# A change to a kernel

A Trainium2 kernel in Tile. Each change is traced through the code before it is run; then its result is given, and at the end why.

## The inputs

From the reference program:

~~~python
D_MODEL = 2048
BATCH = 1
SEQ = 256
DEPTH = 2
N_MIXERS = 2
N_FOX = (DEPTH + 1) // 2
N_SWA = DEPTH // 2
Q_BLOCK = 128
FOX_HEADS = 16
FOX_HEAD_DIM = D_MODEL // FOX_HEADS
FOX_WIDTH = FOX_HEADS * FOX_HEAD_DIM
SWA_HEAD_DIM = 64
SWA_Q_HEADS = D_MODEL // SWA_HEAD_DIM
SWA_KV_HEADS = SWA_Q_HEADS // 8
SWA_GROUP = SWA_Q_HEADS // SWA_KV_HEADS
SWA_WINDOW = 128
ROPE_THETA = 500000.0
ROPE_DIM = SWA_HEAD_DIM // 4
D_FF = 5632
CONV_WIDTH = 3
DEEPNORM_ALPHA = (2.0 * DEPTH) ** 0.25
DEEPNORM_BETA = (8.0 * DEPTH) ** -0.25
LN_EPS = 1e-5
ADA_SCALE = 0.2
MAX_POS_OFFSET = 4096
kernel_name = "hybrid_fox_swa_sink_convffn_deepnorm_adaln"
_drawn_inputs = setup_inputs
def setup_inputs(seed: int = 0) -> dict:
    key = jax.random.key(seed)
    ks = jax.random.split(key, 20)
    f32 = jnp.float32
    n = lambda k, shape, s: (jax.random.normal(k, shape, f32) * s)
    D = D_MODEL
    x = n(ks[0], (BATCH, SEQ, D), 1.0)
    c = n(ks[1], (BATCH, D), 1.0)
    offset = jax.random.randint(ks[2], (BATCH, 1), 0, MAX_POS_OFFSET, dtype=jnp.int32)
    positions = (offset + jnp.arange(SEQ, dtype=jnp.int32)[None, :]).astype(jnp.int32)
    fox_w_in = n(ks[3], (N_FOX, D, 3 * FOX_WIDTH + FOX_HEADS), D ** -0.5)
    fox_b_f = n(ks[4], (N_FOX, FOX_HEADS), 0.1)
    fox_w_o = n(ks[5], (N_FOX, FOX_WIDTH, D), FOX_WIDTH ** -0.5 * DEEPNORM_BETA)
    swa_w_in = n(ks[6], (N_SWA, D, (SWA_Q_HEADS + 2 * SWA_KV_HEADS) * SWA_HEAD_DIM), D ** -0.5)
    swa_sinks = n(ks[7], (N_SWA, SWA_Q_HEADS), 0.5)
    swa_w_o = n(ks[8], (N_SWA, SWA_Q_HEADS * SWA_HEAD_DIM, D), (SWA_Q_HEADS * SWA_HEAD_DIM) ** -0.5 * DEEPNORM_BETA)
    ada_w = n(ks[9], (DEPTH, D, 6 * D), ADA_SCALE * D ** -0.5)
    ada_b = n(ks[10], (DEPTH, 6 * D), 0.02)
    ffn_w_up = n(ks[11], (DEPTH, D, 2 * D_FF), D ** -0.5)
    ffn_conv_w = n(ks[12], (DEPTH, CONV_WIDTH, 2 * D_FF), CONV_WIDTH ** -0.5)
    ffn_conv_b = n(ks[13], (DEPTH, 2 * D_FF), 0.02)
    ffn_w_down = n(ks[14], (DEPTH, D_FF, D), D_FF ** -0.5 * DEEPNORM_BETA)
    ln_mix_g = 1.0 + n(ks[15], (DEPTH, D), 0.02)
    ln_mix_b = n(ks[16], (DEPTH, D), 0.02)
    ln_ffn_g = 1.0 + n(ks[17], (DEPTH, D), 0.02)
    ln_ffn_b = n(ks[18], (DEPTH, D), 0.02)
    return {"x": x, "c": c, "positions": positions,
            "fox_w_in": fox_w_in, "fox_b_f": fox_b_f, "fox_w_o": fox_w_o,
            "swa_w_in": swa_w_in, "swa_sinks": swa_sinks, "swa_w_o": swa_w_o,
            "ada_w": ada_w, "ada_b": ada_b,
            "ffn_w_up": ffn_w_up, "ffn_conv_w": ffn_conv_w, "ffn_conv_b": ffn_conv_b, "ffn_w_down": ffn_w_down,
            "ln_mix_g": ln_mix_g, "ln_mix_b": ln_mix_b, "ln_ffn_g": ln_ffn_g, "ln_ffn_b": ln_ffn_b}
def setup_inputs(seed=0):
    import zlib
    import numpy as np
    out = dict(_drawn_inputs(seed))
    spreads = {}
    factors = {'fox_b_f': 6.275, 'swa_sinks': 8.0, 'ada_b': 2.834, 'ffn_conv_b': 6.378}
    for name, (base, spread) in spreads.items():
        noise = np.random.default_rng([zlib.crc32(name.encode()), seed]).standard_normal(out[name].shape)
        drawn = base * np.exp(spread * noise) if base else spread * noise
        out[name] = __import__('jax').numpy.asarray(drawn.astype(out[name].dtype))
    for name, factor in factors.items():
        out[name] = (out[name] * factor).astype(out[name].dtype)
    return out
~~~

## The kernel

This version passes the check below. Parts that the changes do not touch are left out, as marked.

~~~python
import math
from contextlib import ExitStack
import numpy as np
import concourse.bass as bass
import concourse.tile as tile
from concourse import mybir
from concourse._compat import with_exitstack
F32 = mybir.dt.float32
F32R = mybir.dt.float32r
I32 = mybir.dt.int32
AF = mybir.ActivationFunctionType
ALU = mybir.AluOpType
AX = mybir.AxisListType
P = 128
D = 2048
S = 256
NT = S // P
KC = D // P
DEPTH = 2
FH = 16
FW = 2048
SQ = 32
SKV = 4
SG = SQ // SKV
DH2 = 64
DFF = 5632
CW = 3
ALPHA = (2.0 * DEPTH) ** 0.25
EPS = 1e-5
ROPE_DIM = 16
ROPE_THETA = 500000.0
NEG = -1.0e30
WB = 512
UK = 4
@with_exitstack
def hybrid_trunk(ctx: ExitStack, tc: tile.TileContext, a: dict, out: bass.AP):
    nc = tc.nc
    f32 = lambda t: t.bitcast(F32)
    cst = ctx.enter_context(tc.tile_pool(name="cst", bufs=1))
    wp = ctx.enter_context(tc.tile_pool(name="wp", bufs=5))
    hl = ctx.enter_context(tc.tile_pool(name="hl", bufs=4))
    gp = ctx.enter_context(tc.tile_pool(name="gp", bufs=21))
    tp = ctx.enter_context(tc.tile_pool(name="tp", bufs=4))
    sp = ctx.enter_context(tc.tile_pool(name="sp", bufs=4))
    psp = ctx.enter_context(tc.tile_pool(name="psp", bufs=8, space=bass.MemoryType.PSUM))
    def wtile(name="w"):
        return wp.tile([P, UK, WB], F32, tag="w", name=name)
    def gtile(name="g"):
        return gp.tile([P, 2, S], F32R, tag="g", name=name)
    def ttile(name="t"):
        return tp.tile([P, 2 * S], F32, tag="t", name=name)
    def bank(name="sm"):
        return psp.tile([P, 512], F32, tag="ps", name=name)
    def w_banks():
        return [bank("ws").rearrange("p (a s) -> p a s", a=2) for _ in range(2)]
    def x_banks():
        return [bank("xs") for _ in range(NT)]
    def mm(o, lhsT, rhs, start=False, stop=False, **kw):
        nc.tensor.matmul(o, lhsT, rhs, start=start, stop=stop, **kw)
    def split(h, l, src):
        nc.scalar.copy(h, src)
        nc.vector.tensor_tensor(l, src, f32(h), op=ALU.subtract)
    def split_v(h, l, src):
        nc.vector.tensor_copy(h, src)
        nc.vector.tensor_tensor(l, src, f32(h), op=ALU.subtract)
    rows0 = ttile("rows0").rearrange("p (a b) -> p a b", b=P)
    NADA = 6 * KC
# ... lines 68 to 70 left out
    ident = cst.tile([P, P], F32, name="ident")
# ... lines 72 to 74 left out
    identr = cst.tile([P, P], F32R, name="identr")
    nc.vector.tensor_copy(identr, ident)
    ones = cst.tile([P, P], F32, name="ones")
# ... lines 78 to 84 left out
    mask = cst.tile([P, 2, P], F32R, name="mask")
    nc.vector.tensor_copy(mask, m0)
    sel = cst.tile([P, 2, FH], F32, name="sel")
# ... lines 88 to 92 left out
    x = cst.tile([P, NT, D], F32, name="x")
    csil = cst.tile([KC, P], F32, name="csil")
    nc.scalar.activation(csil, rows0[:KC, 0, :], AF.Silu)
    cact = cst.tile([P, KC], F32, name="cact")
# ... lines 97 to 99 left out
    acol = cst.tile([P, DEPTH, NADA], F32, name="acol")
# ... lines 101 to 103 left out
    NF = 2 * DFF // P
    HR = ROPE_DIM // 2
    lcol = cst.tile([P, 4, DEPTH, KC], F32, name="lcol")
    ccol = cst.tile([P, DEPTH, CW + 1, NF], F32, name="ccol")
    sink = cst.tile([P, SQ], F32, name="sink")
    nsink = cst.tile([P, SQ], F32, name="nsink")
    sint = cst.tile([P, NT, HR], F32, name="sint")
    cost = cst.tile([P, NT, HR], F32, name="cost")
# ... lines 112 to 115 left out
        for q, nm in enumerate(("ln_mix_g", "ln_mix_b", "ln_ffn_g", "ln_ffn_b")):
# ... lines 117 to 138 left out
    def rotary():
        nc.sync.dma_start(sink, a["swa_sinks"][0].partition_broadcast(P))
        posr = cst.tile([NT, P], I32, name="posr")
        nc.sync.dma_start(posr, a["positions"].rearrange("b (t p) -> (b t) p", p=P))
        yield
        nc.vector.tensor_scalar_mul(nsink, sink, -1.0)
        posf = cst.tile([NT, P], F32, name="posf")
        nc.vector.tensor_copy(posf, posr)
        yield
        pt = bank()
        nc.tensor.transpose(pt[:, :NT], posf, ident[:NT, :NT])
        yield
        posc = cst.tile([P, NT], F32, name="posc")
        nc.vector.tensor_copy(posc, pt[:, :NT])
        inv = [float(np.float32(ROPE_THETA ** (-2.0 * i / ROPE_DIM))) for i in range(HR)]
        ang = cst.tile([P, NT, HR], F32, name="ang")
        for i in range(HR):
            nc.vector.tensor_scalar_mul(ang[:, :, i], posc, inv[i])
        nturn = cst.tile([P, NT, HR], F32, name="nturn")
        nint = cst.tile([P, NT, HR], I32, name="nint")
        nc.vector.tensor_scalar_mul(nturn, ang, 1.0 / (2.0 * math.pi))
        nc.vector.tensor_copy(nint, nturn)
        nc.vector.tensor_copy(nturn, nint)
        c1 = 6.28125
        c2 = float(np.float32(np.floor((2 * math.pi - c1) * 2 ** 21) / 2 ** 21))
        c3 = 2 * math.pi - c1 - c2
        for cc in (c1, c2, c3):
            nc.vector.scalar_tensor_tensor(ang, nturn, -cc, ang, op0=ALU.mult, op1=ALU.add)
        PI = float(np.nextafter(np.float32(math.pi), np.float32(0)))
        nc.vector.tensor_scalar(ang, ang, PI, -PI, op0=ALU.min, op1=ALU.max)
        nc.vector.scalar_tensor_tensor(nturn, ang, -1.0, ang, op0=ALU.mult, op1=ALU.max)
        nc.vector.tensor_scalar(nturn, nturn, -1.0, 0.5 * math.pi, op0=ALU.mult, op1=ALU.add)
        yield
        nc.scalar.activation(sint, ang, AF.Sin)
        nc.scalar.activation(cost, nturn, AF.Sin)
    feeds, post = [], []
    def defer(gen):
        post.append(gen)
    def run_post():
        for g in list(post):
            if next(g, post) is post:
                post.remove(g)
    def flush():
        while post:
            run_post()
    def halve(w2):
        h = hl.tile([P, 2, WB], F32R, tag="wh", name="wh")
        l = hl.tile([P, 2, WB], F32R, tag="wl", name="wl")
        split(h, l, w2)
        return h, l
    def stream(wsrc, row0, col, ks, use):
        for u in range(0, len(ks), UK):
            kk = ks[u:u + UK]
            r0 = (row0 + kk[0]) * P
            w = wtile()
            nc.sync.dma_start(w[:, :len(kk), :],
                              wsrc[r0:r0 + len(kk) * P, col:col + WB].rearrange("(k p) f -> p k f", p=P))
            for j in range(0, len(kk), 2):
                if feeds:
                    feeds.pop(0)()
                h, l = halve(w[:, j:j + 2, :])
                run_post()
                use(kk[j], h, l)
                tick()
    def x_mm(ps, kc, h, l, stat, last):
        for i in range(2):
            for t in range(NT):
                xh, xl = stat(kc + i, t)
                mm(ps[t], xh, h[:, i, :], start=kc + i == 0)
                mm(ps[t], xh, l[:, i, :])
                mm(ps[t], xl, h[:, i, :], stop=kc + i == last)
    def w_mm(ps, kc, h, l, last=KC - 1):
        for i in range(2):
            for f in range(4):
# ... lines 213 to 216 left out
                mm(o, wl, hH[:, kc + i, :], stop=kc + i == last, skip_group_check=True)
    def x_stationary(wsrc, col, k0, nk, stat):
        ps = x_banks()
        stream(wsrc, k0, col, list(range(nk)), lambda kc, h, l: x_mm(ps, kc, h, l, stat, nk - 1))
        return ps
    def w_stationary(wsrc, col):
        ps = w_banks()
        stream(wsrc, 0, col, list(range(KC)), lambda kc, h, l: w_mm(ps, kc, h, l))
        return ps
    bg = {"wait": [], "run": [], "n": 0, "at": 0, "gap": 1, "lag": 1}
    def later(gens):
        bg["wait"].extend(gens)
    def step():
        bg["n"] += 1
        for e in list(bg["run"]):
            e[1] += 1
            if e[1] % bg["lag"] == 0 and next(e[0], bg) is bg:
                bg["run"].remove(e)
        if bg["wait"] and bg["n"] >= bg["at"]:
            g = bg["wait"].pop(0)
            bg["at"] = bg["n"] + bg["gap"]
            if next(g, bg) is not bg:
                bg["run"].append([g, 0])
    def drain():
        while bg["wait"] or bg["run"]:
            step()
    def tick():
        ada_tick()
        if not feeds:
            step()
    cols = {}
    gates = {}
    ada_list = [(0, 2), (0, 3), (0, 4), (0, 5), (1, 0), (1, 1), (1, 3), (1, 2), (1, 4), (1, 5)]
    ada = {"gen": None, "debt": 0.0, "rate": 0.0, "gate_free": True}
    def ada_vector(l, v):
        acc = cst.tile([P, D], F32, tag="acc", name="acc")
        if v % 3 == 2:
            nc.gpsimd.memset(acc, 0.0)
            nc.sync.dma_start(acc[0:1, :], a["ada_b"][l:l + 1, v * D:(v + 1) * D])
        for k in range(KC):
            w = wp.tile([P, D], F32, tag="w", name="wa")
            nc.sync.dma_start(w, a["ada_w"][l, k * P:(k + 1) * P, v * D:(v + 1) * D])
            if k == 0 and v % 3 != 2:
                nc.vector.tensor_scalar_mul(acc, w, cact[:, 0:1])
            else:
                nc.vector.scalar_tensor_tensor(acc, w, cact[:, k:k + 1], acc, op0=ALU.mult, op1=ALU.add)
            yield
        if v % 3 == 2:
            while not ada["gate_free"]:
                yield
            ada["gate_free"] = False
            g = cst.tile([P, D], F32, tag="gate", name="gate")
            for j in range(D // 512):
# ... lines 270 to 274 left out
        else:
# ... lines 276 to 279 left out
            cv = cst.tile([P, KC], F32, tag=f"cv{v}", name="cv")
# ... lines 281 to 290 left out
    def ada_tick():
        ada["debt"] += ada["rate"]
        while ada["debt"] >= 1.0:
            ada["debt"] -= 1.0
            ada_step()
    def ada_need(l, v):
        while (l, v) not in cols and (l, v) not in gates:
            ada_step()
    hH = cst.tile([P, KC, S], F32R, name="hH")
    hL = cst.tile([P, KC, S], F32R, name="hL")
    def mod_turn(k):
        ps = bank()
# ... lines 303 to 313 left out
    def hstat(kc, t):
        return hH[:, kc, t * P:(t + 1) * P], hL[:, kc, t * P:(t + 1) * P]
    def modulate(G, B, norm):
        def feed(k):
            if k % 4 == 0:
                norm(k // 4)
            mod_pair(G, B, k, mod_turn(k))
        feeds.extend([lambda k=k: feed(k) for k in range(0, KC, 2)])
        for _ in range(2):
            feeds.pop(0)()
    def opening(halves, proj):
        CB = 2 * P
        for v in range(2):
            cols[0, v] = cst.tile([P, KC], F32, tag=f"cv{v}", name="cv")
        def sums(cb, v, acc, ps):
            for hf in range(2):
                w = wp.tile([P, KC // 2, CB], F32, tag="w", name="wo")
                r0 = hf * (D // 2)
                nc.sync.dma_start(w, a["ada_w"][0, r0:r0 + D // 2, v * D + cb * CB:v * D + (cb + 1) * CB]
                                  .rearrange("(k p) f -> p k f", p=P))
                for k in range(KC // 2):
                    kc = hf * (KC // 2) + k
                    if k >= KC // 2 - 1:
                        for j in range(2):
                            c = 2 * v + j
                            mm(ps[:, c:c + 1], w[:, k, j * P:(j + 1) * P], cact[:, kc:kc + 1],
                               start=c == 0 and kc == KC // 2 - 1, skip_group_check=True)
                    elif kc < 2:
                        nc.vector.tensor_scalar_mul(acc[:, v, k % 2, :], w[:, k, :], cact[:, kc:kc + 1])
                    else:
                        nc.vector.scalar_tensor_tensor(acc[:, v, k % 2, :], w[:, k, :], cact[:, kc:kc + 1],
                                                       acc[:, v, k % 2, :], op0=ALU.mult, op1=ALU.add)
        accs = cst.tile([P, D], F32, tag="acc", name="oacc").rearrange("p (c v q f) -> p c v q f", c=2, v=2, q=2)
        for cb in range(D // CB + 1):
# ... lines 348 to 369 left out
    stats = cst.tile([P, NT, D // 512, nc.vector.BN_STATS_DIM], F32, name="stats")
    mhalf = cst.tile([P, 1], F32, name="mhalf")
    nc.gpsimd.memset(mhalf, -0.5)
    def residual(ps, d, gate, last):
        for t in range(NT):
            tmp = ttile()
            nc.vector.tensor_tensor(tmp, ps[t], gate[:, d * 512:(d + 1) * 512], op=ALU.mult)
            xs = x[:, t, d * 512:(d + 1) * 512]
            nc.vector.tensor_tensor(xs, xs, tmp, op=ALU.add)
            if last:
                nc.vector.bn_stats(stats[:, t, d, :], xs)
            yield
    def moments():
        mvs = []
        for t in range(NT):
            mv = sp.tile([P, 2], F32, tag="mv", name="mv")
            nc.vector.bn_aggr(mv, stats[:, t].rearrange("p a b -> p (a b)"))
            rs = sp.tile([P, 1], F32, tag="rs", name="rs")
            nc.gpsimd.tensor_scalar_add(rs, mv[:, 1:2], EPS)
            nc.gpsimd.tensor_tensor(rs, rs, mhalf, op=ALU.pow)
            mvs.append((mv, rs))
        return mvs
    def normaliser():
        mvs = moments()
        def chunk(d):
            for t in range(NT):
                xs = x[:, t, d * 512:(d + 1) * 512]
                nc.vector.tensor_scalar(xs, xs, mvs[t][0][:, 0:1], mvs[t][1], op0=ALU.subtract, op1=ALU.mult)
        return chunk
    def ln_rows(name, l):
        gb = wp.tile([P, D], F32, tag="w", name="lng")
        bb = wp.tile([P, D], F32, tag="w", name="lnb")
        nc.sync.dma_start(gb, a[name + "_g"][l].partition_broadcast(P))
        nc.sync.dma_start(bb, a[name + "_b"][l].partition_broadcast(P))
        return gb, bb
    def affine(name, l):
        gb, bb = ln_rows(name, l)
        yield
        for d in range(D // 512):
            c = slice(d * 512, (d + 1) * 512)
            for t in range(NT):
                nc.vector.scalar_tensor_tensor(x[:, t, c], x[:, t, c], ALPHA, gb[:, c], op0=ALU.mult, op1=ALU.mult)
                nc.vector.scalar_tensor_tensor(x[:, t, c], bb[:, c], ALPHA, x[:, t, c], op0=ALU.mult, op1=ALU.add)
                yield
    def scaled():
        for d in range(D // 512):
            nc.scalar.mul(x[:, :, d * 512:(d + 1) * 512], x[:, :, d * 512:(d + 1) * 512], ALPHA)
            yield
    def merged(l, v, lng, lnb, ll):
        sh, sc = cols[l, v], cols[l, v + 1]
        G = sp.tile([P, KC], F32, tag="G", name="G")
        B = sp.tile([P, KC], F32, tag="B", name="B")
        nc.vector.tensor_tensor(G, sc, lcol[:, lng, ll, :], op=ALU.mult)
        nc.vector.tensor_tensor(B, sc, lcol[:, lnb, ll, :], op=ALU.mult)
        nc.vector.tensor_tensor(B, B, sh, op=ALU.add)
        return G, B
    def probs(S_ps, skc=None, nskc=None):
        regs = ((0, P), (P, 3 * P))
        nm = sp.tile([P, 2], F32, tag="nm", name="nm")
        for r, (b, e) in enumerate(regs):
            nc.vector.tensor_reduce(nm[:, r:r + 1], S_ps[:, b:e], axis=AX.X, op=ALU.max, negate=True)
        if skc is not None:
            nc.vector.tensor_scalar_min(nm, nm, nskc)
        pr = tp.tile([P, 3 * P], F32, tag="pr", bufs=2, name="pr")
        ss = sp.tile([P, 2], F32, tag="ss", name="ss")
        for r, (b, e) in enumerate(regs):
            nc.scalar.activation(pr[:, b:e], S_ps[:, b:e], AF.Exp, bias=nm[:, r:r + 1],
                                 accum_out=ss[:, r:r + 1])
        if skc is not None:
            es = sp.tile([P, 2], F32, tag="es", name="es")
            nc.scalar.activation(es, nm, AF.Exp, bias=skc)
            nc.vector.tensor_tensor(ss, ss, es, op=ALU.add)
        nc.vector.reciprocal(ss, ss)
        for r, (b, e) in enumerate(regs):
            nc.vector.tensor_scalar_mul(pr[:, b:e], pr[:, b:e], ss[:, r:r + 1])
        return pr
    def attend(scores, o_halves, v, sinks=()):
        sps = bank("S")
        scores(sps)
        yield
        pr = probs(sps, *sinks)
        yield
        tps = bank("T")
        for b in range(3):
            nc.tensor.transpose(tps[:, b * P:(b + 1) * P], pr[:, b * P:(b + 1) * P], ident)
        yield
        pT = f32(gtile("pT")).rearrange("p a b -> p (a b)")[:, :3 * P]
        nc.scalar.copy(pT, tps[:, :3 * P])
        yield
        ops = bank("o")
        for b, (d0, s0, s1) in enumerate(((0, 0, 2 * P), (P, 2 * P, 3 * P))):
            mm(ops[:, d0:S], v(b), pT[:, s0:s1], start=b == 0, stop=b == 1, skip_group_check=True)
        yield
        rr, oh, ol = o_halves()
        split(oh, ol, ops[rr, :S])
    def o_tile(kc):
        if kc >= KC - 4:
            return hH[:, kc, :], hL[:, kc, :]
        g = gtile("oT")
        return g[:, 0, :], g[:, 1, :]
    def out_proj(oT, full, w_o, l):
        def stat(kc, t):
            while kc not in full:
                step()
            return oT[kc][0][:, t * P:(t + 1) * P], oT[kc][1][:, t * P:(t + 1) * P]
        ps = {d: x_banks() for d in range(2)}
        def part(d, ks):
            stream(w_o, 0, d * WB, ks, lambda kc, h, l_: x_mm(ps[d], kc, h, l_, stat, KC - 1))
        for ks in (range(0, 8), range(8, 12)):
            for d in range(2):
                part(d, list(ks))
        ada_need(l, 2)
        for d in range(D // WB):
            if d < 2:
                part(d, list(range(12, KC)))
            else:
                ps[d] = x_banks()
                part(d, list(range(KC)))
            defer(residual(ps[d], d, gates[l, 2], True))
        flush()
        ada["gate_free"] = True
    def fox(l, j):
        w_in, w_o = a["fox_w_in"][j], a["fox_w_o"][j]
        scale = float(P) ** -0.5
        A0 = cst.tile([P, S], F32, name="A0")
        Bm = cst.tile([P, S], F32R, name="Bm")
        bfc = cst.tile([P, 1], F32, name="bfc")
        nc.gpsimd.memset(bfc, 0.0)
        for b in range(4):
            nc.sync.dma_start(bfc[32 * b:32 * b + FH, :], a["fox_b_f"][j:j + 1].rearrange("l h -> h l"))
        wf = wp.tile([P, KC, FH], F32, tag="w", name="wf")
# ... lines 501 to 538 left out
        ready = []
        oT, full = {}, set()
        def evac_v(ps, V, then=None):
            for t in range(NT):
                v = f32(gtile("v")).rearrange("p a b -> p (a b)")
                nc.scalar.copy(v, ps[t])
                V.append(v)
                yield
            if then is not None:
                later(then)
        def evac_qk(ps, part, qk):
            for b in range(2):
                th, tl = gtile("qh"), gtile("ql")
                if part == 0:
                    o = ttile().rearrange("p (j s) -> p j s", j=2)
                    nc.scalar.mul(o, ps[b], scale)
                    split_v(th, tl, o)
                else:
                    split(th, tl, ps[b])
                qk.append((th, tl))
                yield
        def head(blk, hh, q, k, V):
            h = blk * 4 + hh
            assert ready
            qh, ql = (i[:, hh % 2, :] for i in q[hh // 2])
            kh, kl = (i[:, hh % 2, :] for i in k[hh // 2])
            A = tp.tile([P, S], F32R, tag="A", bufs=2, name="A")
            nc.vector.tensor_scalar(A, A0, sel[:, 0, h:h + 1], sel[:, 1, h:h + 1],
                                    op0=ALU.mult, op1=ALU.add)
            yield
            def scores(sps):
                for r in range(2):
                    o = sps[:, r * P:(r + 1) * P + r * P]
                    qs = slice(r * P, (r + 1) * P)
                    ks = slice(0, (r + 1) * P)
                    mm(o, A[:, qs], Bm[:, ks], start=True, skip_group_check=True)
                    mm(o, qh[:, qs], kh[:, ks], skip_group_check=True)
                    mm(o, qh[:, qs], kl[:, ks], skip_group_check=True)
                    mm(o, ql[:, qs], kh[:, ks], skip_group_check=True)
                    mm(sps[:, 2 * r * P:(2 * r + 1) * P], identr, mask[:, 1, :], stop=True,
                       skip_group_check=True)
            def o_halves():
                oT[h] = o_tile(h)
                full.add(h)
                return slice(0, P), oT[h][0], oT[h][1]
            hs = slice(hh * P, (hh + 1) * P)
            yield from attend(scores, o_halves, lambda b: V[b][:, hs])
        pq, pk, pv = w_banks(), w_banks(), x_banks()
        def first_halves(k):
            rows = slice(k * P, (k + 2) * P)
            wa, wb = wtile(), wtile()
            ws = (wa[:, 0:2, :], wa[:, 2:4, :], wb[:, 0:2, :])
            for w2, col in zip(ws, (0, FW, 2 * FW)):
                nc.sync.dma_start(w2, w_in[rows, col:col + WB].rearrange("(k p) f -> p k f", p=P))
            return [halve(w2) for w2 in ws]
        def first_block(k, hs):
            w_mm(pq, k, *hs[0])
            w_mm(pk, k, *hs[1])
            x_mm(pv, k, *hs[2], hstat, KC - 1)
        opening(first_halves, first_block)
        later([forget(), columns(), rotary(), scaled()])
        ada["rate"] = 0.55
        for blk in range(4):
            q, k, V = [], [], []
            if blk > 0:
                pq = w_stationary(w_in, blk * WB)
            defer(evac_qk(pq, 0, q))
            if blk > 0:
                pk = w_stationary(w_in, FW + blk * WB)
            defer(evac_qk(pk, 1, k))
            if blk > 0:
                pv = x_stationary(w_in, 2 * FW + blk * WB, 0, KC, hstat)
            defer(evac_v(pv, V, [head(blk, hh, q, k, V) for hh in range(4)]))
        out_proj(oT, full, w_o, l)
    def rope(t, buf, nh):
        t1, t2, t3 = (tp.tile([P, SG, HR], F32, tag=n, bufs=1, name=n)[:, :nh, :] for n in ("r1", "r2", "r3"))
        a1, a2 = buf[:, :, 0:HR], buf[:, :, HR:2 * HR]
        cs = cost[:, t:t + 1, :].broadcast_to([P, nh, HR])
        sn = sint[:, t:t + 1, :].broadcast_to([P, nh, HR])
        nc.vector.tensor_tensor(t1, a1, sn, op=ALU.mult)
        nc.vector.tensor_tensor(t2, a2, sn, op=ALU.mult)
        nc.vector.tensor_tensor(t3, a1, cs, op=ALU.mult)
        nc.vector.tensor_tensor(a2, a2, cs, op=ALU.mult)
        nc.vector.tensor_tensor(a1, t3, t2, op=ALU.subtract)
        nc.vector.tensor_tensor(a2, a2, t1, op=ALU.add)
    def swa(l, j):
        w_in, w_o = a["swa_w_in"][j], a["swa_w_o"][j]
        KOFF = SQ * DH2
        kT = [[gtile("kT") for _ in range(SKV // 2)] for _ in range(2)]
        V = [f32(gtile("V")).rearrange("p a (h u d) -> p (a h) u d", h=2, u=2) for _ in range(NT)]
        oT, full = {}, set()
        def evac_kv(t, ps):
            kv = ttile("kv")
            nc.scalar.copy(kv, ps)
            kk = kv[:, 0:SKV * DH2].rearrange("p (h d) -> p h d", d=DH2)
            vv = kv[:, SKV * DH2:].rearrange("p (h d) -> p h d", d=DH2)
            rope(t, kk, SKV)
            kd = ttile("kd")
            kdv = kd.rearrange("p (h u d) -> p h u d", u=2, d=DH2)
            for dup in range(2):
                nc.scalar.copy(kdv[:, :, dup, :], kk)
            yield
            for dup in range(2):
                nc.scalar.copy(V[t][:, :, dup, :], vv)
            kp = bank("kp")
            for h in range(SKV):
                nc.tensor.transpose(kp[:, h * P:(h + 1) * P], kd[:, h * P:(h + 1) * P], ident)
            kpv = kp.rearrange("p (h s) -> p h s", s=P)
            yield
            for b in range(SKV // 2):
                split(kT[0][b][:, :, t * P:(t + 1) * P], kT[1][b][:, :, t * P:(t + 1) * P],
                      kpv[:, 2 * b:2 * b + 2, :])
        def evac_q(g, ps):
            qs_, qT = [], []
            for t in range(NT):
                qb = ttile("qb")
                nc.scalar.mul(qb, ps[t], DH2 ** -0.5)
                rope(t, qb.rearrange("p (h d) -> p h d", d=DH2), SG)
                qs_.append(qb)
            yield
            qps = []
            for pp in range(2):
                qp = bank("qp")
                for jj in range(2):
                    for t in range(NT):
                        pr = 2 * pp + jj
                        nc.tensor.transpose(qp[:, (2 * jj + t) * P:(2 * jj + t + 1) * P],
                                            qs_[t][:, pr * P:(pr + 1) * P], ident)
                qps.append(qp)
            yield
            for pp in range(2):
                th, tl = gtile("qh"), gtile("ql")
                split(th, tl, qps[pp].rearrange("p (j s) -> p j s", j=2))
                qT.append((th, tl))
            later([head(g, e, qT) for e in range(SG)])
        def head(g, e, qT):
            h = g * SG + e
            pr = e // 2
            qh, ql = (q[:, pr % 2, :] for q in qT[pr // 2])
            rr = slice((e % 2) * DH2, (e % 2 + 1) * DH2)
            kh, kl = (kT[i][g // 2][rr, g % 2, :] for i in range(2))
            def scores(sps):
                for r in range(2):
                    o = sps[:, r * P:(r + 1) * P + r * P]
                    qs = slice(r * P, (r + 1) * P)
                    ks = slice(0, (r + 1) * P)
                    mk = mask[:, 1, :] if r == 0 else mask.rearrange("p a b -> p (a b)")
                    mm(o, identr, mk, start=True, skip_group_check=True)
                    mm(o, qh[rr, qs], kh[:, ks], skip_group_check=True)
                    mm(o, qh[rr, qs], kl[:, ks], skip_group_check=True)
                    mm(o, ql[rr, qs], kh[:, ks], stop=True, skip_group_check=True)
            def o_halves():
                kc = h // 2
                if e % 2 == 0:
                    oT[kc] = o_tile(kc)
                else:
                    full.add(kc)
                return rr, oT[kc][0][rr, :], oT[kc][1][rr, :]
            vd = lambda v: v[:, g].rearrange("p u d -> p (u d)")
            yield from attend(scores, o_halves, lambda b: vd(V[b]),
                              (sink[:, h:h + 1], nsink[:, h:h + 1]))
        ps = x_stationary(w_in, KOFF, 0, KC, hstat)
        for t in range(NT):
            defer(evac_kv(t, ps[t]))
        for g in range(SKV):
            ps = x_stationary(w_in, g * WB, 0, KC, hstat)
            defer(evac_q(g, ps))
        out_proj(oT, full, w_o, l)
    def conv_ffn(l):
        w_up, w_dn = a["ffn_w_up"][l], a["ffn_w_down"][l]
        NB = DFF // WB
        cw = lambda j, f: ccol[:, l, j, f:f + 1]
        def conv(pf, f):
            u = tp.tile([P, S], F32, tag="u", bufs=3, name="u")
            nc.scalar.activation(u, pf, AF.Identity, bias=cw(CW, f), scale=cw(2, f))
            nc.vector.scalar_tensor_tensor(u[:, 1:], pf[:, :S - 1], cw(1, f), u[:, 1:],
                                           op0=ALU.mult, op1=ALU.add)
            nc.vector.scalar_tensor_tensor(u[:, 2:], pf[:, :S - 2], cw(0, f), u[:, 2:],
                                           op0=ALU.mult, op1=ALU.add)
            return u
        def evac(ps, f0, then):
            u = None
            for f in range(5):
                v = conv(ps[f // 2][:, f % 2, :], f0 + f) if f < 4 else None
                if u is not None:
                    then(f - 1, u)
                u = v
                yield
        def silu(sil):
            def f_(f, u):
                nc.scalar.activation(sil[f // 2][:, (f % 2) * S:(f % 2 + 1) * S], u, AF.Silu)
            return f_
        def gated(sil, gT):
            def f_(f, u):
                nc.vector.tensor_tensor(u, u, sil[f // 2][:, (f % 2) * S:(f % 2 + 1) * S], op=ALU.mult)
                g = gtile("gT")
                split(g[:, 0, :], g[:, 1, :], u)
                gT.append(g)
            return f_
        sbs = [(0, 4), (4, 8), (8, NB)]
        for si, (b0, b1) in enumerate(sbs):
            gT = []
            for b in range(b0, b1):
                ps = w_stationary(w_up, b * WB)
                sil = [ttile("sil") for _ in range(2)]
                defer(evac(ps, b * 4, silu(sil)))
                ps = w_stationary(w_up, DFF + b * WB)
                defer(evac(ps, DFF // P + b * 4, gated(sil, gT)))
            def stat(kc, t):
                while kc >= len(gT):
                    run_post()
                return gT[kc][:, 0, t * P:(t + 1) * P], gT[kc][:, 1, t * P:(t + 1) * P]
            if si == 0:
                drain()
            ada_need(l, 5)
            for d in range(D // WB):
                ps = x_stationary(w_dn, d * WB, b0 * 4, (b1 - b0) * 4, stat)
                defer(residual(ps, d, gates[l, 5], si == len(sbs) - 1))
        flush()
        ada["gate_free"] = True
    for l in range(DEPTH):
        if l > 0:
            ada_need(l, 0)
            ada_need(l, 1)
            modulate(*merged(l, 0, 2, 3, l - 1), normaliser())
            later([affine("ln_ffn", l - 1)])
            ada["rate"] = 0.5
            swa(l, l // 2)
        else:
            fox(l, l // 2)
        ada_need(l, 3)
        ada_need(l, 4)
        modulate(*merged(l, 3, 0, 1, l), normaliser())
        later([affine("ln_mix", l)])
        ada["rate"] = (0.27, 0.3)[l]
        conv_ffn(l)
    gb, bb = ln_rows("ln_ffn", DEPTH - 1)
    mvs = moments()
    ov = out[0].rearrange("(t p) d -> p t d", p=P)
    for d in range(D // 512):
        c = slice(d * 512, (d + 1) * 512)
        for t in range(NT):
            mv, rs = mvs[t]
            nc.vector.scalar_tensor_tensor(x[:, t, c], x[:, t, c], mv[:, 0:1], gb[:, c],
                                           op0=ALU.subtract, op1=ALU.mult)
            nc.vector.scalar_tensor_tensor(x[:, t, c], x[:, t, c], rs, bb[:, c], op0=ALU.mult, op1=ALU.add)
        nc.sync.dma_start(ov[:, :, c], x[:, :, c])
_INS = ["x", "c", "positions", "fox_w_in", "fox_b_f", "fox_w_o", "swa_w_in", "swa_sinks", "swa_w_o",
        "ada_w", "ada_b", "ffn_w_up", "ffn_conv_w", "ffn_conv_b", "ffn_w_down",
        "ln_mix_g", "ln_mix_b", "ln_ffn_g", "ln_ffn_b"]
def kernel(**inputs):
# ... lines 790 to 796 left out
    for name in _INS:
        v = _np.ascontiguousarray(inputs[name])
        arrays[f"in_{name}_dram"] = v
        args[name] = nc.dram_tensor(f"in_{name}_dram", v.shape, _mybir.dt.from_np(v.dtype),
                                    kind="ExternalInput").ap()
    out = nc.dram_tensor("out_0_dram", (1, S, D), F32, kind="ExternalOutput").ap()
# ... lines 803 to 807 left out
~~~

## The check

Each version is built for the chip and then run in the instruction-level simulator with its race detector on. The run must end, and the outputs must be finite and agree with the reference within bounds. A version can fail by a data race, a semaphore race, a deadlock, NaN or inf, wrong values, a read of memory that it has not written, or a refusal by the build. The simulator fills memory that was never written with NaN and refuses most reads of bytes that still belong to an earlier tile. Tile gives a tile its slot at its first write; tiles of one tag take their slots in the order in which the code first writes them, while other ready work may be reordered; a deadlock over slots is found when the kernel is built. The race detector takes semaphore waits and drains, with what follows from them, as order. Queue order serves between TensorE's matmuls and transposes, except in the row-tile case below; on another engine it does not order a compute instruction's write after an earlier compute instruction's read, whatever the distance. It also counts as data races, when nothing orders them, two engines on one PSUM bank and 32-partition quadrant, reads included; two matmuls from different row tiles of one tiling mode into one bank and quadrant; and two Pool instructions in which different Q7 cores both read or both write the same 16 partitions, the cores being counted from each operand's start partition. A wait on an engine's compute instruction covers its earlier compute instructions. Most reads of SBUF or PSUM bytes last written under another tensor's name are refused, padding included.

## Change 1, to the kernel above

~~~diff
--- before.py
+++ after.py
@@ -35,16 +35,18 @@
 @with_exitstack
 def hybrid_trunk(ctx: ExitStack, tc: tile.TileContext, a: dict, out: bass.AP):
     nc = tc.nc
+    if []:
+        ctx.enter_context(tc.manual_schedule(engines={getattr(mybir.EngineType, e) for e in []}))
     f32 = lambda t: t.bitcast(F32)
     cst = ctx.enter_context(tc.tile_pool(name="cst", bufs=1))
-    wp = ctx.enter_context(tc.tile_pool(name="wp", bufs=5))
+    wp = ctx.enter_context(tc.tile_pool(name="wp", bufs=10))
     hl = ctx.enter_context(tc.tile_pool(name="hl", bufs=4))
-    gp = ctx.enter_context(tc.tile_pool(name="gp", bufs=21))
+    gp = ctx.enter_context(tc.tile_pool(name="gp", bufs=24))
     tp = ctx.enter_context(tc.tile_pool(name="tp", bufs=4))
     sp = ctx.enter_context(tc.tile_pool(name="sp", bufs=4))
     psp = ctx.enter_context(tc.tile_pool(name="psp", bufs=8, space=bass.MemoryType.PSUM))
     def wtile(name="w"):
-        return wp.tile([P, UK, WB], F32, tag="w", name=name)
+        return wp.tile([P, 2, WB], F32, tag="w", name=name)
     def gtile(name="g"):
         return gp.tile([P, 2, S], F32R, tag="g", name=name)
     def ttile(name="t"):
@@ -57,6 +59,9 @@
         return [bank("xs") for _ in range(NT)]
     def mm(o, lhsT, rhs, start=False, stop=False, **kw):
         nc.tensor.matmul(o, lhsT, rhs, start=start, stop=stop, **kw)
+    def pin(ins, on=True):
+        if on:
+            tc.keep_in_program_order(ins)
     def split(h, l, src):
         nc.scalar.copy(h, src)
         nc.vector.tensor_tensor(l, src, f32(h), op=ALU.subtract)
@@ -171,7 +176,15 @@
         yield
         nc.scalar.activation(sint, ang, AF.Sin)
         nc.scalar.activation(cost, nturn, AF.Sin)
-    feeds, post = [], []
+    feeds, post, work = [], [], []
+    def then(fn):
+        work.append(fn)
+        if len(work) == 1 and not ahead[0]:
+            settle()
+    ahead = [0]
+    def settle(left=0):
+        while work and (ahead[0] > left or not left):
+            work.pop(0)()
     def defer(gen):
         post.append(gen)
     def run_post():
@@ -184,22 +197,25 @@
     def halve(w2):
         h = hl.tile([P, 2, WB], F32R, tag="wh", name="wh")
         l = hl.tile([P, 2, WB], F32R, tag="wl", name="wl")
-        split(h, l, w2)
+        pin(nc.scalar.copy(h, w2), False)
+        pin(nc.vector.tensor_tensor(l, w2, f32(h), op=ALU.subtract), False)
         return h, l
     def stream(wsrc, row0, col, ks, use):
-        for u in range(0, len(ks), UK):
-            kk = ks[u:u + UK]
-            r0 = (row0 + kk[0]) * P
+        for kc in ks[::2]:
+            r0 = (row0 + kc) * P
             w = wtile()
-            nc.sync.dma_start(w[:, :len(kk), :],
-                              wsrc[r0:r0 + len(kk) * P, col:col + WB].rearrange("(k p) f -> p k f", p=P))
-            for j in range(0, len(kk), 2):
-                if feeds:
-                    feeds.pop(0)()
-                h, l = halve(w[:, j:j + 2, :])
+            pin(nc.sync.dma_start(w, wsrc[r0:r0 + 2 * P, col:col + WB].rearrange("(k p) f -> p k f", p=P)), True)
+            if feeds:
+                feeds.pop(0)()
+            h, l = halve(w)
+            def go(kc=kc, h=h, l=l):
+                ahead[0] -= 1
                 run_post()
-                use(kk[j], h, l)
+                use(kc, h, l)
                 tick()
+            ahead[0] += 1
+            work.append(go)
+            settle(2)
     def x_mm(ps, kc, h, l, stat, last):
         for i in range(2):
             for t in range(NT):
@@ -254,13 +270,15 @@
             nc.gpsimd.memset(acc, 0.0)
             nc.sync.dma_start(acc[0:1, :], a["ada_b"][l:l + 1, v * D:(v + 1) * D])
         for k in range(KC):
-            w = wp.tile([P, D], F32, tag="w", name="wa")
-            nc.sync.dma_start(w, a["ada_w"][l, k * P:(k + 1) * P, v * D:(v + 1) * D])
-            if k == 0 and v % 3 != 2:
-                nc.vector.tensor_scalar_mul(acc, w, cact[:, 0:1])
-            else:
-                nc.vector.scalar_tensor_tensor(acc, w, cact[:, k:k + 1], acc, op0=ALU.mult, op1=ALU.add)
-            yield
+            for c in range(0, D, D // 2):
+                w = wtile("wa").rearrange("p a f -> p (a f)")
+                pin(nc.sync.dma_start(w, a["ada_w"][l, k * P:(k + 1) * P, v * D + c:v * D + c + D // 2]), True)
+                ac = acc[:, c:c + D // 2]
+                if k == 0 and v % 3 != 2:
+                    pin(nc.vector.tensor_scalar_mul(ac, w, cact[:, 0:1]), True)
+                else:
+                    pin(nc.vector.scalar_tensor_tensor(ac, w, cact[:, k:k + 1], ac, op0=ALU.mult, op1=ALU.add), True)
+                yield
         if v % 3 == 2:
             while not ada["gate_free"]:
                 yield
@@ -326,18 +344,18 @@
         for v in range(2):
             cols[0, v] = cst.tile([P, KC], F32, tag=f"cv{v}", name="cv")
         def sums(cb, v, acc, ps):
-            for hf in range(2):
-                w = wp.tile([P, KC // 2, CB], F32, tag="w", name="wo")
-                r0 = hf * (D // 2)
-                nc.sync.dma_start(w, a["ada_w"][0, r0:r0 + D // 2, v * D + cb * CB:v * D + (cb + 1) * CB]
+            QK = 1024 // CB
+            for kq in range(0, KC, QK):
+                w = wp.tile([P, QK, CB], F32, tag="w", name="wo")
+                nc.sync.dma_start(w, a["ada_w"][0, kq * P:(kq + QK) * P, v * D + cb * CB:v * D + (cb + 1) * CB]
                                   .rearrange("(k p) f -> p k f", p=P))
-                for k in range(KC // 2):
-                    kc = hf * (KC // 2) + k
-                    if k >= KC // 2 - 1:
+                for k in range(QK):
+                    kc = kq + k
+                    if kc % 8 >= 8 - 1:
                         for j in range(2):
                             c = 2 * v + j
                             mm(ps[:, c:c + 1], w[:, k, j * P:(j + 1) * P], cact[:, kc:kc + 1],
-                               start=c == 0 and kc == KC // 2 - 1, skip_group_check=True)
+                               start=c == 0 and kc == 8 - 1, skip_group_check=True)
                     elif kc < 2:
                         nc.vector.tensor_scalar_mul(acc[:, v, k % 2, :], w[:, k, :], cact[:, kc:kc + 1])
                     else:
@@ -397,10 +415,12 @@
                 nc.vector.tensor_scalar(xs, xs, mvs[t][0][:, 0:1], mvs[t][1], op0=ALU.subtract, op1=ALU.mult)
         return chunk
     def ln_rows(name, l):
-        gb = wp.tile([P, D], F32, tag="w", name="lng")
-        bb = wp.tile([P, D], F32, tag="w", name="lnb")
-        nc.sync.dma_start(gb, a[name + "_g"][l].partition_broadcast(P))
-        nc.sync.dma_start(bb, a[name + "_b"][l].partition_broadcast(P))
+        gb, bb = [], []
+        for c in range(0, D, D // 2):
+            for b, nm in ((gb, "_g"), (bb, "_b")):
+                w = wtile("ln")
+                nc.sync.dma_start(w.rearrange("p a f -> p (a f)"), a[name + nm][l, c:c + D // 2].partition_broadcast(P))
+                b += [w[:, 0, :], w[:, 1, :]]
         return gb, bb
     def affine(name, l):
         gb, bb = ln_rows(name, l)
@@ -408,8 +428,8 @@
         for d in range(D // 512):
             c = slice(d * 512, (d + 1) * 512)
             for t in range(NT):
-                nc.vector.scalar_tensor_tensor(x[:, t, c], x[:, t, c], ALPHA, gb[:, c], op0=ALU.mult, op1=ALU.mult)
-                nc.vector.scalar_tensor_tensor(x[:, t, c], bb[:, c], ALPHA, x[:, t, c], op0=ALU.mult, op1=ALU.add)
+                nc.vector.scalar_tensor_tensor(x[:, t, c], x[:, t, c], ALPHA, gb[d], op0=ALU.mult, op1=ALU.mult)
+                nc.vector.scalar_tensor_tensor(x[:, t, c], bb[d], ALPHA, x[:, t, c], op0=ALU.mult, op1=ALU.add)
                 yield
     def scaled():
         for d in range(D // 512):
@@ -430,7 +450,7 @@
             nc.vector.tensor_reduce(nm[:, r:r + 1], S_ps[:, b:e], axis=AX.X, op=ALU.max, negate=True)
         if skc is not None:
             nc.vector.tensor_scalar_min(nm, nm, nskc)
-        pr = tp.tile([P, 3 * P], F32, tag="pr", bufs=2, name="pr")
+        pr = f32(gtile("pr")).rearrange("p a b -> p (a b)")[:, :3 * P]
         ss = sp.tile([P, 2], F32, tag="ss", name="ss")
         for r, (b, e) in enumerate(regs):
             nc.scalar.activation(pr[:, b:e], S_ps[:, b:e], AF.Exp, bias=nm[:, r:r + 1],
@@ -441,9 +461,9 @@
             nc.vector.tensor_tensor(ss, ss, es, op=ALU.add)
         nc.vector.reciprocal(ss, ss)
         for r, (b, e) in enumerate(regs):
-            nc.vector.tensor_scalar_mul(pr[:, b:e], pr[:, b:e], ss[:, r:r + 1])
+            nc.scalar.mul(pr[:, b:e], pr[:, b:e], ss[:, r:r + 1])
         return pr
-    def attend(scores, o_halves, v, sinks=()):
+    def attend(scores, o_halves, rr, v, sinks=()):
         sps = bank("S")
         scores(sps)
         yield
@@ -458,9 +478,9 @@
         yield
         ops = bank("o")
         for b, (d0, s0, s1) in enumerate(((0, 0, 2 * P), (P, 2 * P, 3 * P))):
-            mm(ops[:, d0:S], v(b), pT[:, s0:s1], start=b == 0, stop=b == 1, skip_group_check=True)
-        yield
-        rr, oh, ol = o_halves()
+            mm(ops[rr, d0:S], v(b), pT[:, s0:s1], start=b == 0, stop=b == 1, skip_group_check=True)
+        yield
+        oh, ol = o_halves()
         split(oh, ol, ops[rr, :S])
     def o_tile(kc):
         if kc >= KC - 4:
@@ -473,26 +493,27 @@
                 step()
             return oT[kc][0][:, t * P:(t + 1) * P], oT[kc][1][:, t * P:(t + 1) * P]
         ps = {d: x_banks() for d in range(2)}
+        then(lambda: ada.update(rate=(1.2, 1.0)[l]))
         def part(d, ks):
             stream(w_o, 0, d * WB, ks, lambda kc, h, l_: x_mm(ps[d], kc, h, l_, stat, KC - 1))
         for ks in (range(0, 8), range(8, 12)):
             for d in range(2):
                 part(d, list(ks))
-        ada_need(l, 2)
+        then(lambda: ada_need(l, 2))
         for d in range(D // WB):
             if d < 2:
                 part(d, list(range(12, KC)))
             else:
                 ps[d] = x_banks()
                 part(d, list(range(KC)))
-            defer(residual(ps[d], d, gates[l, 2], True))
+            then(lambda d=d: defer(residual(ps[d], d, gates[l, 2], True)))
+        settle()
         flush()
         ada["gate_free"] = True
     def fox(l, j):
         w_in, w_o = a["fox_w_in"][j], a["fox_w_o"][j]
         scale = float(P) ** -0.5
-        A0 = cst.tile([P, S], F32, name="A0")
-        Bm = cst.tile([P, S], F32R, name="Bm")
+        A0, Bm = f32(gtile("A0"))[:, 0, :], gtile("Bm")[:, 0, :]
         bfc = cst.tile([P, 1], F32, name="bfc")
         nc.gpsimd.memset(bfc, 0.0)
         for b in range(4):
@@ -550,9 +571,8 @@
             for b in range(2):
                 th, tl = gtile("qh"), gtile("ql")
                 if part == 0:
-                    o = ttile().rearrange("p (j s) -> p j s", j=2)
-                    nc.scalar.mul(o, ps[b], scale)
-                    split_v(th, tl, o)
+                    nc.scalar.mul(th, ps[b], scale)
+                    nc.vector.scalar_tensor_tensor(tl, ps[b], scale, f32(th), op0=ALU.mult, op1=ALU.subtract)
                 else:
                     split(th, tl, ps[b])
                 qk.append((th, tl))
@@ -562,7 +582,7 @@
             assert ready
             qh, ql = (i[:, hh % 2, :] for i in q[hh // 2])
             kh, kl = (i[:, hh % 2, :] for i in k[hh // 2])
-            A = tp.tile([P, S], F32R, tag="A", bufs=2, name="A")
+            A = gtile("A")[:, 0, :]
             nc.vector.tensor_scalar(A, A0, sel[:, 0, h:h + 1], sel[:, 1, h:h + 1],
                                     op0=ALU.mult, op1=ALU.add)
             yield
@@ -580,14 +600,13 @@
             def o_halves():
                 oT[h] = o_tile(h)
                 full.add(h)
-                return slice(0, P), oT[h][0], oT[h][1]
+                return oT[h]
             hs = slice(hh * P, (hh + 1) * P)
-            yield from attend(scores, o_halves, lambda b: V[b][:, hs])
+            yield from attend(scores, o_halves, slice(0, P), lambda b: V[b][:, hs])
         pq, pk, pv = w_banks(), w_banks(), x_banks()
         def first_halves(k):
             rows = slice(k * P, (k + 2) * P)
-            wa, wb = wtile(), wtile()
-            ws = (wa[:, 0:2, :], wa[:, 2:4, :], wb[:, 0:2, :])
+            ws = [wtile() for _ in range(3)]
             for w2, col in zip(ws, (0, FW, 2 * FW)):
                 nc.sync.dma_start(w2, w_in[rows, col:col + WB].rearrange("(k p) f -> p k f", p=P))
             return [halve(w2) for w2 in ws]
@@ -597,18 +616,18 @@
             x_mm(pv, k, *hs[2], hstat, KC - 1)
         opening(first_halves, first_block)
         later([forget(), columns(), rotary(), scaled()])
-        ada["rate"] = 0.55
+        ada["rate"] = 1.2
         for blk in range(4):
             q, k, V = [], [], []
             if blk > 0:
                 pq = w_stationary(w_in, blk * WB)
-            defer(evac_qk(pq, 0, q))
+            then(lambda ps=pq, q=q: defer(evac_qk(ps, 0, q)))
             if blk > 0:
                 pk = w_stationary(w_in, FW + blk * WB)
-            defer(evac_qk(pk, 1, k))
+            then(lambda ps=pk, k=k: defer(evac_qk(ps, 1, k)))
             if blk > 0:
                 pv = x_stationary(w_in, 2 * FW + blk * WB, 0, KC, hstat)
-            defer(evac_v(pv, V, [head(blk, hh, q, k, V) for hh in range(4)]))
+            then(lambda ps=pv, V=V, hs=[head(blk, hh, q, k, V) for hh in range(4)]: defer(evac_v(ps, V, hs)))
         out_proj(oT, full, w_o, l)
     def rope(t, buf, nh):
         t1, t2, t3 = (tp.tile([P, SG, HR], F32, tag=n, bufs=1, name=n)[:, :nh, :] for n in ("r1", "r2", "r3"))
@@ -625,21 +644,20 @@
         w_in, w_o = a["swa_w_in"][j], a["swa_w_o"][j]
         KOFF = SQ * DH2
         kT = [[gtile("kT") for _ in range(SKV // 2)] for _ in range(2)]
-        V = [f32(gtile("V")).rearrange("p a (h u d) -> p (a h) u d", h=2, u=2) for _ in range(NT)]
+        Vg = f32(gtile("V"))
+        V = [Vg[:, t, :] for t in range(NT)]
         oT, full = {}, set()
         def evac_kv(t, ps):
             kv = ttile("kv")
             nc.scalar.copy(kv, ps)
             kk = kv[:, 0:SKV * DH2].rearrange("p (h d) -> p h d", d=DH2)
-            vv = kv[:, SKV * DH2:].rearrange("p (h d) -> p h d", d=DH2)
             rope(t, kk, SKV)
             kd = ttile("kd")
             kdv = kd.rearrange("p (h u d) -> p h u d", u=2, d=DH2)
             for dup in range(2):
                 nc.scalar.copy(kdv[:, :, dup, :], kk)
             yield
-            for dup in range(2):
-                nc.scalar.copy(V[t][:, :, dup, :], vv)
+            nc.scalar.copy(V[t], kv[:, SKV * DH2:])
             kp = bank("kp")
             for h in range(SKV):
                 nc.tensor.transpose(kp[:, h * P:(h + 1) * P], kd[:, h * P:(h + 1) * P], ident)
@@ -693,16 +711,16 @@
                     oT[kc] = o_tile(kc)
                 else:
                     full.add(kc)
-                return rr, oT[kc][0][rr, :], oT[kc][1][rr, :]
-            vd = lambda v: v[:, g].rearrange("p u d -> p (u d)")
-            yield from attend(scores, o_halves, lambda b: vd(V[b]),
+                return oT[kc][0][rr, :], oT[kc][1][rr, :]
+            yield from attend(scores, o_halves, rr, lambda b: V[b][:, g * DH2:(g + 1) * DH2],
                               (sink[:, h:h + 1], nsink[:, h:h + 1]))
         ps = x_stationary(w_in, KOFF, 0, KC, hstat)
         for t in range(NT):
-            defer(evac_kv(t, ps[t]))
+            then(lambda t=t, ps=ps: defer(evac_kv(t, ps[t])))
+        then(lambda: ada.update(rate=0.2))
         for g in range(SKV):
             ps = x_stationary(w_in, g * WB, 0, KC, hstat)
-            defer(evac_q(g, ps))
+            then(lambda g=g, ps=ps: defer(evac_q(g, ps)))
         out_proj(oT, full, w_o, l)
     def conv_ffn(l):
         w_up, w_dn = a["ffn_w_up"][l], a["ffn_w_down"][l]
@@ -724,6 +742,7 @@
                     then(f - 1, u)
                 u = v
                 yield
+                yield
         def silu(sil):
             def f_(f, u):
                 nc.scalar.activation(sil[f // 2][:, (f % 2) * S:(f % 2 + 1) * S], u, AF.Silu)
@@ -735,25 +754,30 @@
                 split(g[:, 0, :], g[:, 1, :], u)
                 gT.append(g)
             return f_
-        sbs = [(0, 4), (4, 8), (8, NB)]
+        sbs = [(0, 6), (6, NB)]
         for si, (b0, b1) in enumerate(sbs):
             gT = []
+            then(lambda: ada.update(rate=(0.54, 0.4)[l]))
             for b in range(b0, b1):
                 ps = w_stationary(w_up, b * WB)
                 sil = [ttile("sil") for _ in range(2)]
-                defer(evac(ps, b * 4, silu(sil)))
+                then(lambda ps=ps, b=b, sil=sil: defer(evac(ps, b * 4, silu(sil))))
                 ps = w_stationary(w_up, DFF + b * WB)
-                defer(evac(ps, DFF // P + b * 4, gated(sil, gT)))
-            def stat(kc, t):
+                then(lambda ps=ps, b=b, sil=sil, gT=gT: defer(evac(ps, DFF // P + b * 4, gated(sil, gT))))
+            def stat(kc, t, gT=gT):
                 while kc >= len(gT):
                     run_post()
                 return gT[kc][:, 0, t * P:(t + 1) * P], gT[kc][:, 1, t * P:(t + 1) * P]
-            if si == 0:
-                drain()
-            ada_need(l, 5)
+            def ready(si=si):
+                if si == 0:
+                    drain()
+                ada_need(l, 5)
+                ada["rate"] = (0.8, 0.4)[l]
+            then(ready)
             for d in range(D // WB):
                 ps = x_stationary(w_dn, d * WB, b0 * 4, (b1 - b0) * 4, stat)
-                defer(residual(ps, d, gates[l, 5], si == len(sbs) - 1))
+                then(lambda ps=ps, d=d, si=si: defer(residual(ps, d, gates[l, 5], si == len(sbs) - 1)))
+        settle()
         flush()
         ada["gate_free"] = True
     for l in range(DEPTH):
@@ -762,7 +786,7 @@
             ada_need(l, 1)
             modulate(*merged(l, 0, 2, 3, l - 1), normaliser())
             later([affine("ln_ffn", l - 1)])
-            ada["rate"] = 0.5
+            ada["rate"] = 1.0
             swa(l, l // 2)
         else:
             fox(l, l // 2)
@@ -770,7 +794,6 @@
         ada_need(l, 4)
         modulate(*merged(l, 3, 0, 1, l), normaliser())
         later([affine("ln_mix", l)])
-        ada["rate"] = (0.27, 0.3)[l]
         conv_ffn(l)
     gb, bb = ln_rows("ln_ffn", DEPTH - 1)
     mvs = moments()
@@ -779,9 +802,9 @@
         c = slice(d * 512, (d + 1) * 512)
         for t in range(NT):
             mv, rs = mvs[t]
-            nc.vector.scalar_tensor_tensor(x[:, t, c], x[:, t, c], mv[:, 0:1], gb[:, c],
+            nc.vector.scalar_tensor_tensor(x[:, t, c], x[:, t, c], mv[:, 0:1], gb[d],
                                            op0=ALU.subtract, op1=ALU.mult)
-            nc.vector.scalar_tensor_tensor(x[:, t, c], x[:, t, c], rs, bb[:, c], op0=ALU.mult, op1=ALU.add)
+            nc.vector.scalar_tensor_tensor(x[:, t, c], x[:, t, c], rs, bb[d], op0=ALU.mult, op1=ALU.add)
         nc.sync.dma_start(ov[:, :, c], x[:, :, c])
 _INS = ["x", "c", "positions", "fox_w_in", "fox_b_f", "fox_w_o", "swa_w_in", "swa_sinks", "swa_w_o",
         "ada_w", "ada_b", "ffn_w_up", "ffn_conv_w", "ffn_conv_b", "ffn_w_down",
~~~

### Trace

1. Hunks in order.
- `if []:` never runs. `wp` goes from 5 to 10 slots, `gp` from 21 to 24, `wtile` becomes [P,2,512].
- `pin` wraps `keep_in_program_order`.
- `then`/`settle`/`ahead` form a work queue.
- `split` is inlined in `halve`. `stream` loads two k-chunks per DMA and defers `use` through `go`.
- `ada_vector` loads half rows, with twice the yields.
- `sums` uses [P,4,256] tiles.
- `ln_rows` returns two lists of four 512-wide slices each, from four "w" tiles; `affine` and the tail index `gb[d]`.
- `pr` moves to tag "g"; its scaling moves to ScalarE.
- `attend` writes `ops[rr]`.
- `out_proj`, `fox`, `swa` defers go through `then`; rates change.
- `A0`, `Bm`, `A` move to tag "g". The q split reads PSUM directly.
- `swa` V becomes one undoubled g tile.
- `evac` gains a yield. `sbs` becomes (0,6),(6,11).

2. SBUF per partition. "w": old 5 × 8192 = 40960. New tiles are 2×512×4 = 4096, `wo` 4×256×4 = 4096, `wf` 1024, so 10 × 4096 = 40960. "g" adds 3 × 2048 = 6144. Removed: "pr" 2×1536 = 3072, "A" 2×1024 = 2048, `A0` and `Bm` 2048, together 7168. The net is −1024, so space does not refuse the build.

3. Queue mechanics. `stream` adds 1 to `ahead`, appends `go`, calls `settle(2)`, which pops while `ahead > 2`. Trips 1 and 2 pop nothing; trip 3 pops `go` 1. At stream end two `go`s remain; `then(fn)` queues behind them, so each evacuation is traced after its last matmul. With `work` empty (fox block 0), `then` runs at once. `settle()` drains all before `flush()`. Tags "wh"/"wl" hold three live tiles of 4 slots. Lambdas bind `ps`, `gT`, `d` by default; `ps[d]` in `out_proj` is keyed per d. No stale binding appears.

4. Feeds. `modulate` pops k=0,2, leaving six. Trip j pops one before `go` j−2, so `hH[kc]` is written earlier relative to its use than before. `tick` steps `affine` only once `feeds` is empty, at trip 6, after `norm(3)` at k=12 (trip 5) and the k=14 turn (trip 6). Order on `x` holds.

5. Tag "g" in `conv_ffn`: do 24 slots suffice? Superblock 0 has 6 blocks × 4 = 24 `gT` tiles, all read by four down streams: exactly 24. Attention tiles are dead, since `out_proj` read every `oT` and `A0`/`Bm` were last read by the heads. Superblock 1's first `gT` is written in the gated evac of block 6, deferred after two more streams, hence traced after the last down matmul of superblock 0. It then needs 20 slots. The count fits with none to spare.

6. Doubled yields in `evac`: 10 yields, so about 11 `run_post` calls, against 8 `go`s per stream. Silu evac deferred after stream A: call 1 conv0, call 3 conv1 and silu0, call 5 silu1, call 7 silu2, call 9 silu3. The gated evac is deferred after stream B's eight calls; in call 9 the older generator runs first and writes `sil[1]` second half; gated f=0 reads `sil` at its call 3. Every `sil` half is written before its read. Tag "u" (3 slots): at call 9 the silu evac frees u3 before the gated conv0; two live at most. Tag "t": next block's `sil` first write falls at call 3 of the following stream, while the old pair is read until call 1 of it; `residual` uses one at a time. Four slots hold. `stat` spins `run_post` with the gated evac already in `post`, so it ends.

7. `ready` and `affine`. `drain()` finishes `affine` before the first `residual`, which is queued later. `affine` holds four "w" tiles through 17 steps beside three stream tiles and `wa` tiles freed at once: under 10.

8. Tag "g" in fox. Standing: `A0`, `Bm` 2. Per block q 4, k 4, V 2 = 10. `oT` heads 0–11 accumulate to 12. Heads of block b start after its V evac, one per step, seven steps long, so they end near step 11 of block b+1, whose q evac starts at step 9. Block 3 projection: 2 + 8 `oT` (blocks 0,1) + block 2's 10 + up to 4 new `oT` + transients. Block 2's q/k tiles die after scores (steps 2–5), leaving 2+8+V 2 = 12 plus `A`, `pr`, `pT`, `oT`. Peak near step 3: 2+8+10 = 20, plus head0 `pr`, `A` of heads 1,2 → about 23; step 5: pair 0's four tiles are released after head 1's scores, making room for `pT`. Block 3's heads: 2+12+10 = 24 before any transient. Head 12's `A = gtile("A")` is the 25th.

9. Is that 24 real? At the start of block 3's heads, `oT[0..11]` are live: their last reads are in the d=3 stream of `out_proj`, which also needs `oT[12..15]`. q (`th, tl` × 2 = 4), k 4 and V 2 are unread until scores, which need `A`. `A0` is read by `tensor_scalar(A, A0, ...)` for all four heads; `Bm` by every `scores`. `o_tile` uses `hH` only for `kc >= 12`. The passing code gives 12+10 = 22 against 21 slots, which conflicts and needs resolving: V is evacuated last and the old count should deadlock too. Recount `evac_v`: NT = 2 tiles; `evac_qk`: two per b, four per part; `oT`: heads 0–11. The sum stays 22 unless block 2's `oT` are traced later than block 3's heads need, and they are written long before.

10. Resolution. Slots are given at first write, and scores of heads 12,13 need only q/k, not V; but in the old code V is first written before those heads, with 12+8 = 20, V0 the 21st. V1 waits for a slot; heads 12 and 13 run their scores (old `A`, `pr` in other tags, ready work reorderable), releasing four q/k pair-0 tiles, and V1 proceeds. That explains the pass. In the new code same-tag first writes keep code order: after V1 takes slot 24, `A` of head 12 needs slot 25. No live tile can release: q/k/`Bm` readers are score matmuls, which read `A`; `A0` waits on the `A` writes; V waits on `pT`; `oT[0..11]` wait on streams d=2,3 whose banks and queue follow `oT[12..15]`. Could `oT` reads for d=2,3 run early? `x_mm` for d=2 needs two banks while d=0,1 hold four open; d=3 two more makes eight, leaving none for "S", and tag "ps" first writes keep code order, where head 12's "S" precedes them. The cycle is closed.

11. Remaining places. `ops[rr]` with 64 columns at partition 0 or 64 is a column tile matching its output start. `V[b]` slices are written in `evac_kv` first. The q split reads one PSUM input, VectorE ordered after ScalarE through `th`. `forget`, `columns` and `ada_step` are partly left out.

12. Weighing. The slot cycle of steps 8–10 arises at build time on every schedule, ahead of any run-time fault. Its weak point is the release rule for `oT`, which step 10 tested. The forecast is a deadlock over tag "g" at head 12's `A`.

Verdict before the run: it deadlocks (chance of passing: 22 in 100).

### Result

The version deadlocked.

~~~text
DeadlockException: Deadlock detected!
Tile acc_4756 (needed by I-4757, InstMemset from kernel.py::270) is waiting for a slot of tag 'acc' (without tag= or offset=, a tile's tag is its name) of pool 'cst' (bufs=1); all of that tag's slots are held by acc_3932.
Tile A_4293 (needed by I-4294, InstTensorScalarPtr from kernel.py::586) is waiting for a slot of tag 'g' of pool 'gp' (bufs=24); all of that tag's slots are held by A0_134, Bm_135, oT_2077, oT_2122, oT_2163, oT_2202, oT_2880, oT_2929, oT_2970, oT_3012, oT_3757, oT_3806, oT_3861, oT_3899, qh_3726, qh_3775, qh_4046, qh_4071, ql_3727, ql_3776, ql_4047, ql_4072, v_4232, v_4255.
Tile wh_4426 (needed by I-4428, InstTensorCopy from kernel.py::200) is waiting for a slot of tag 'wh' (without tag= or offset=, a tile's tag is its name) of pool 'hl' (bufs=4); all of that tag's slots are held by wh_4274, wh_4297, wh_4334, wh_4378.
Tile wa_4593 (needed by I-4594, InstDMACopy from kernel.py::275) is waiting for a slot of tag 'w' of pool 'wp' (bufs=10); all of that tag's slots are held by w_4424, w_4472, w_4512, w_4547, w_4575, wa_4442, wa_4490, wa_4530, wa_4533, wa_4565.
If the tiles on a line above must be live at the same time, raise bufs= for their tag or give some of them another tag.
  line 826, in kernel: with _tile.TileContext(nc) as tc:
~~~

## Trying a fix

Steps 8 to 10 found this fault. A_4293 is head 12's `A`. The 24 holders of "g" are A0_134, Bm_135, twelve oT, eight q/k halves (all named qh or ql), v_4232 and v_4255. One slot must come free before it, without exceeding the old space.

~~~diff
--- before.py
+++ after.py
@@ -514,5 +514,6 @@
         w_in, w_o = a["fox_w_in"][j], a["fox_w_o"][j]
         scale = float(P) ** -0.5
-        A0, Bm = f32(gtile("A0"))[:, 0, :], gtile("Bm")[:, 0, :]
+        A0 = cst.tile([P, S], F32, name="A0")
+        Bm = gtile("Bm")[:, 0, :]
         bfc = cst.tile([P, 1], F32, name="bfc")
         nc.gpsimd.memset(bfc, 0.0)
~~~

Standing "g" tiles fall to 23, so head 12's `A` takes the 24th slot. Its scores pass that slot to head 13's `A`, whose scores free it and four pair-0 tiles before `pr` of head 12 needs one. `A0` costs 1024 bytes per partition, exactly the saving of step 2. The margin is one slot. A fault that the build deadlock hid, in the rates, the 24 `gT` tiles or the order of PSUM banks, is the main risk. Chance of passing: 66 in 100.

The patched version passed the check.

The run confirms that one slot taken out of "g" lets the build order the instructions, that the space fits, and that no hidden fault follows in the simulator; the patched version was not run on a chip. The patch cures the fault for the check. It gives up only the move of `A0` into "g"; `Bm`, `A` and `pr` stay there. The run does not test the claimed slot handover from head to head on its own. In code order `pr` of head 12 comes before head 13's `scores`, not after them as the try says. Those matmuls wait for no "g" tile beyond head 13's `A`, so they can be ordered ahead while `pr` waits for its slot.

## Why change 1 failed

The rule is that a tile whose tag has no free slot waits until a holder is released, and a holder is released only after its last use. When every holder's last use waits, directly or through other work, for the waiting tile, nothing moves. Before the change `A` had its own tag with two slots, so once a block's q and k were written, `scores` could run and free them without another "g" slot.

On a chip. The build stops while the instructions are being ordered, so no program exists and nothing reaches a chip.

The trace in hindsight. Step 8 decided it: "2+12+10 = 24 before any transient", with `A` the 25th. Step 10 closed the cycle correctly; its account of the original kernel (22 tiles against 21 slots, relieved by `scores`) is a reading of the code, not shown by a run.

Step 7 says "through 17 steps", but `affine` has 1 + 4 × 2 = 9 yields; its conclusion is unaffected. Step 8 misnumbers the steps of block 2's heads: `evac_v` calls `later(then)` on its third `run_post` call, so the four `scores` fall at steps 4 to 7 of the next stream, not "steps 2–5"; the count of 24 for block 3 does not rest on this.

Step 8 counted `A0` and `Bm` without the left-out `forget`; the message confirms both live. The patched version keeps 24 `gT` in 24 slots, the doubled yields and `ops[rr]`, so the conclusions of steps 5, 6 and 11 hold in the simulator. The trace named no second fault, and the run showed none.

To carry over. When tiles with their own tag or pool are moved into a shared tag, count the tiles live at the fullest point, long-lived ones included, against `bufs`. Where the count exceeds `bufs`, check that whenever a tile waits for a slot, at least one holder can be released without it.
